# A change to a kernel

A Trainium2 kernel in Tile. Each change is traced through the code before it is run; then its result is given, and at the end why.

## The inputs

From the reference program:

~~~python
D_MODEL = 2048
BATCH = 1
SEQ = 256
DEPTH = 2
D_MIX = D_MODEL
D_SSM = D_MIX // 2
D_ATTN = D_MIX - D_SSM
SSM_GROUP = 16
N_SSM_GROUPS = D_SSM // SSM_GROUP
SSM_STATE = 64
ATTN_HEAD_DIM = 64
ATTN_V_DIM = 2 * ATTN_HEAD_DIM
N_ATTN_HEADS = D_ATTN // ATTN_V_DIM
QK_WIDTH = N_ATTN_HEADS * 2 * ATTN_HEAD_DIM
ROT_DIM = ATTN_HEAD_DIM // 4
ROPE_THETA = 500000.0
Q_BLOCK = 128
DT_MIN = 0.001
DT_MAX = 0.1
LN_EPS = 1e-5
RMS_EPS = 1e-5
DEEPNORM_ALPHA = (2.0 * DEPTH) ** 0.25
DEEPNORM_BETA = (8.0 * DEPTH) ** -0.25
PROJ_SIZES = (D_SSM, D_SSM, QK_WIDTH, QK_WIDTH, D_ATTN, D_ATTN)
D_IN_PROJ = sum(PROJ_SIZES)
PROJ_SPLITS = tuple(int(s) for s in np.cumsum(PROJ_SIZES)[:-1])
kernel_name = "hymba_s5_diffattn_deepnorm_encoder"
~~~

The reference program's inputs, by name, type and shape:

~~~text
x: float32 [1, 256, 2048]
ln_emb_g: float32 [2048]
ln_emb_b: float32 [2048]
w_in: float32 [2, 2048, 6144]
ssm_lam_re: float32 [2, 2, 64, 64]
ssm_lam_im: float32 [2, 2, 64, 64]
ssm_log_step: float32 [2, 2, 64]
ssm_b_re: float32 [2, 2, 64, 64, 16]
ssm_b_im: float32 [2, 2, 64, 64, 16]
ssm_c_re: float32 [2, 2, 64, 16, 64]
ssm_c_im: float32 [2, 2, 64, 16, 64]
ssm_d: float32 [2, 1024]
w_glu: float32 [2, 1024, 1024]
b_glu: float32 [2, 1024]
lambda_q1: float32 [2, 64]
lambda_k1: float32 [2, 64]
lambda_q2: float32 [2, 64]
lambda_k2: float32 [2, 64]
attn_norm_g: float32 [2, 128]
w_out: float32 [2, 2048, 2048]
ln_g: float32 [2, 2048]
ln_b: float32 [2, 2048]
~~~

## The kernel

This version passes the check below. Parts that the changes do not touch are left out, as marked.

~~~python
import math
from contextlib import ExitStack
import concourse.bass as bass
import concourse.tile as tile
from concourse import mybir
from concourse._compat import with_exitstack
F32 = mybir.dt.float32
F32R = mybir.dt.float32r
AF = mybir.ActivationFunctionType
ALU = mybir.AluOpType
AX = mybir.AxisListType
D = 2048
S = 256
DEPTH = 2
# ... lines 15 to 17 left out
KT = 4
EPS = 1e-5
ALPHA = (2.0 * DEPTH) ** 0.25
TWO_PI = 2.0 * math.pi
MAGIC = 12582912.0
CW1 = 6.28125
CW2 = 1.9350051879882812e-3
CW3 = 3.0199159819567529e-7
# ... lines 26 to 31 stand in the diff
    tc: tile.TileContext,
    x: bass.AP,
    ln_emb_g: bass.AP,
    ln_emb_b: bass.AP,
    w_in: bass.AP,
    ssm_lam_re: bass.AP,
# ... lines 38 to 41 left out
    ssm_c_re: bass.AP,
    ssm_c_im: bass.AP,
    ssm_d: bass.AP,
# ... lines 45 to 56 left out
):
    nc = tc.nc
    V, A, PE, GP, SY = nc.vector, nc.scalar, nc.tensor, nc.gpsimd, nc.sync
    mult, add, sub = ALU.mult, ALU.add, ALU.subtract
    sb = ctx.enter_context(tc.tile_pool(name="sb", bufs=1))
    pp = ctx.enter_context(tc.tile_pool(name="pp", bufs=1, space=bass.MemoryType.PSUM))
    def T(shape, tag, bufs=1, dt=F32):
        return sb.tile(shape, dt, tag=tag, name=tag, bufs=bufs)
    def PS(shape, tag, bufs):
        return pp.tile(shape, F32, tag=tag, name=tag, bufs=bufs)
    def tp_bank(shape):
        return PS(shape, "tp", 2)
    def ss_bank(shape):
        return PS(shape, "ss", 2)
    cst = T([128, C_W], "cst")
    SY.dma_start(cst, consts)
    ident = cst[:, C_ID:C_ID + 128]
    sel = cst[:, C_SEL:C_SEL + 64]
    eye = cst[:, C_EYE:C_EYE + 16]
    maskf = cst[:, C_MF:C_MF + 1]
    maskb = cst[:, C_MB:C_MB + 1]
    cos = cst[:, C_COS:C_COS + 256]
    sin = cst[:, C_SIN:C_SIN + 256]
    halfpi = cst[:, C_HP:C_HP + 1]
    mhalf = T([128, 2], "mhalf")
    GP.memset(mhalf, -0.5)
# ... lines 83 to 107 stand in the diff
            return
        l, kind, cb, s = jobs[i]
        src = {"in": w_in, "glu": w_glu, "out": w_out}[kind][l]
        raw = T([128, KT, 256], "raw", RAW_BUFS)
        SY.dma_start(
            raw,
            src[s * KT * 128:(s + 1) * KT * 128, cb * 256:(cb + 1) * 256].rearrange("(k p) c -> p k c", p=128),
        )
        raws[i] = raw
    def do_split(i):
        if i >= len(jobs):
            return
        raw = raws.pop(i)
        wh = T([128, KT, 256], "wh", SPLIT_AHEAD + 1, F32R)
        wl = T([128, KT, 256], "wl", SPLIT_AHEAD + 1, F32R)
        A.copy(wh, raw)
        V.tensor_tensor(wl, raw, wh.bitcast(F32), sub)
        split[i] = (wh, wl)
    def mm3(o, lh, ll, rh, rl, first, last):
# ... lines 127 to 134 stand in the diff
        SY.dma_start(gt, gsrc.unsqueeze(0).to_broadcast([128, D]))
# ... lines 136 to 142 stand in the diff
            V.bn_aggr(mv, st[:, i].rearrange("p c s -> p (c s)"))
            rstd = T([128, 1], "rstd", 2)
            GP.tensor_scalar(rstd, mv[:, 1:2], EPS, None, add)
# ... lines 146 to 155 stand in the diff
                V.scalar_tensor_tensor(r[:, i, cs], r[:, i, cs], ms[i][:, 0:1], gt[:, cs], sub, mult)
                V.scalar_tensor_tensor(r[:, i, cs], r[:, i, cs], rs[i], bt[:, cs], mult, add)
            if dst is None:
                SY.dma_start(xres[:, cs].rearrange("(i p) d -> p i d", p=128), r[:, :, cs])
                for k2 in range(2):
                    t = tp_bank([128, 2, 256])
                    for k in range(2):
# ... lines 163 to 177 stand in the diff
        for l in range(2):
            ps = slice(64 * l, 64 * l + 64)
            SY.dma_start(lr[ps].rearrange("g (d p) -> g d p", d=2), ssm_lam_re[l].rearrange("d g p -> g d p"))
            SY.dma_start(li[ps].rearrange("g (d p) -> g d p", d=2), ssm_lam_im[l].rearrange("d g p -> g d p"))
            for d in range(2):
                SY.dma_start(ls[ps, d:d + 1], ssm_log_step[l, d].unsqueeze(1))
        step = T([128, 2], "p_st")
        A.activation(step, ls, AF.Exp)
        for d in range(2):
            dsl = slice(64 * d, 64 * d + 64)
            V.tensor_scalar(zr[:, dsl], lr[:, dsl], step[:, d:d + 1], None, mult)
# ... lines 189 to 194 stand in the diff
            V.scalar_tensor_tensor(zi, n, -cw, zi, mult, add)
        V.tensor_scalar(zi, zi, 3.1415925, -3.1415925, ALU.min, ALU.max)
# ... lines 197 to 202 stand in the diff
        den = zr
        V.tensor_tensor(den, lr, lr, mult)
        V.tensor_tensor(t0, li, li, mult)
        V.tensor_tensor(den, den, t0, add)
        V.tensor_tensor(cr, nr, lr, mult)
        V.tensor_tensor(t0, ai, li, mult)
        V.tensor_tensor(cr, cr, t0, add)
# ... lines 210 to 215 stand in the diff
        def cmul(dr, di, pr, pi, qr, qi):
            V.tensor_tensor(dr, pr, qr, mult)
            V.tensor_tensor(t0, pi, qi, mult)
            V.tensor_tensor(dr, dr, t0, sub)
            V.tensor_tensor(di, pr, qi, mult)
            V.tensor_tensor(t0, pi, qr, mult)
# ... lines 222 to 235 stand in the diff
                for j in range(4):
                    PE.transpose(t[:, j, :], tab[ls_, 4 * q + j, :], ident[ls_, ls_])
                for half in range(2):
                    hs = slice(64 * half, 64 * half + 64)
# ... lines 240 to 275 stand in the diff
            t = tp_bank([128, 4, 128])
# ... lines 277 to 440 stand in the diff
        for i, src in enumerate((lambda_q1, lambda_k1, lambda_q2, lambda_k2)):
            SY.dma_start(t[:, i, :], src[l:l + 1, :].to_broadcast([128, 64]))
        tv = t.rearrange("p (m k) d -> p m k d", m=2)
        V.tensor_tensor(tv[:, :, 0, :], tv[:, :, 0, :], tv[:, :, 1, :], mult)
        s2 = T([128, 2], "ls2", 2)
        V.tensor_reduce(s2, tv[:, :, 0, :], AX.X, add)
        e2 = T([128, 2], "le2", 2)
        A.activation(e2, s2, AF.Exp)
        neg = T([128, 1], "nlam", 2)
        init = 0.8 - 0.6 * math.exp(-0.3 * l)
        V.scalar_tensor_tensor(neg, e2[:, 1:2], -init, e2[:, 0:1], add, sub)
        gs = T([128, 1], "gsc", 2)
# ... lines 453 to 529 stand in the diff
    load_gb(gt, bt, ln_emb_g, ln_emb_b)
    for i in range(RAW_BUFS):
        load(i)
    st = T([128, 2, 4, 6], "st")
    for i in range(2):
        for c in range(4):
            ln_stats(r, i, c, st)
# ... lines 537 to 653 stand in the diff
    c = np.zeros((128, C_W), f32)
    c[:, C_ID:C_ID + 128] = np.eye(128)
    for g in range(4):
        for d in range(2):
            for i in range(16):
                p = 32 * g + 16 * d + i
# ... lines 660 to 677 left out
_INS = ['x', 'ln_emb_g', 'ln_emb_b', 'w_in', 'ssm_lam_re', 'ssm_lam_im', 'ssm_log_step',
        'ssm_b_re', 'ssm_b_im', 'ssm_c_re', 'ssm_c_im', 'ssm_d', 'w_glu', 'b_glu',
        'lambda_q1', 'lambda_k1', 'lambda_q2', 'lambda_k2', 'attn_norm_g', 'w_out', 'ln_g', 'ln_b']
_OUTS = [((1, S, D), 'float32')]
def kernel(**inputs):
# ... lines 683 to 689 left out
    for name in _INS + ['consts']:
        a = _constants() if name == 'consts' else _np.ascontiguousarray(inputs[name])
        arrays[f"in_{name}_dram"] = a
        args.append(nc.dram_tensor(f"in_{name}_dram", a.shape, _mybir.dt.from_np(a.dtype), kind="ExternalInput").ap())
    for i, (shape, dtype) in enumerate(_OUTS):
        dt = _mybir.dt.from_np(_np.dtype(dtype))
        args.append(nc.dram_tensor(f"out_{i}_dram", shape, dt, kind="ExternalOutput").ap())
# ... lines 697 to 701 left out
~~~

## The check

Each version is built for the chip and then run in the instruction-level simulator with its race detector on. The run must end, and the outputs must be finite and agree with the reference within bounds. A version can fail by a data race, a semaphore race, a deadlock, NaN or inf, wrong values, a read of memory that it has not written, or a refusal by the build. The simulator fills memory that was never written with NaN and refuses most reads of bytes that still belong to an earlier tile. Tile gives a tile its slot at its first write; tiles of one tag take their slots in the order in which the code first writes them, while other ready work may be reordered; a deadlock over slots is found when the kernel is built.

## Change 1, to the kernel above

~~~diff
--- before.py
+++ after.py
@@ -26,6 +26,7 @@
 C_ID, C_SEL, C_EYE, C_MF, C_MB, C_COS, C_SIN, C_HP, C_W = 0, 128, 192, 208, 209, 210, 466, 722, 723
 RAW_BUFS = 4
 SPLIT_AHEAD = 2
+BUDGET = 1.45
 @with_exitstack
 def kernel_body(
     ctx: ExitStack,
@@ -83,25 +84,27 @@
     xv = x[0].rearrange("(k j) d -> j k d", j=4)
     ov = out[0].rearrange("(k j) d -> j k d", j=4)
     xres = tc.dram_tile([S, D], F32, name="xres")
+    rpart = tc.dram_tile([S, D], F32, name="rpart")
     u_dr = tc.dram_tile([1024, S], F32, name="u_dr")
     y_dr = tc.dram_tile([1024, S], F32, name="y_dr")
     tab_dr = tc.dram_tile([128, 5, 256], F32, name="tab_dr")
     tabs = {}
     jobs = []
     for l in range(DEPTH):
-        order = list(range(4))
+        for s in range(4):
+            jobs += [(l, "in", 0, s), (l, "in", 1, s)]
+        order = [2, 3]
         for hp in range(4):
             order += [8 + hp, 12 + hp, 16 + hp]
         order += list(range(20, 24)) + list(range(4, 8))
         for cb in order:
-            for s in range(4):
-                jobs.append((l, "in", cb, s))
+            jobs += [(l, "in", cb, s) for s in range(4)]
+        for cb in range(8):
+            jobs += [(l, "out", cb, 2), (l, "out", cb, 3)]
         for cb in range(4):
-            for s in range(2):
-                jobs.append((l, "glu", cb, s))
+            jobs += [(l, "glu", cb, 0), (l, "glu", cb, 1)]
         for cb in range(8):
-            for s in (2, 3, 0, 1):
-                jobs.append((l, "out", cb, s))
+            jobs += [(l, "out", cb, 0), (l, "out", cb, 1)]
     raws, split = {}, {}
     def load(i):
         if i >= len(jobs):
@@ -127,8 +130,19 @@
         PE.matmul(o, lhsT=lh, rhs=rh, start=first, stop=False, skip_group_check=True)
         PE.matmul(o, lhsT=lh, rhs=rl, start=False, stop=False, skip_group_check=True)
         PE.matmul(o, lhsT=ll, rhs=rh, start=False, stop=last, skip_group_check=True)
+    class Pair:
+        def __init__(self):
+            self.h = [T([128, 8, 256], f"xh{i}", 1, F32R) for i in range(1)]
+            self.l = [T([128, 8, 256], f"xl{i}", 1, F32R) for i in range(1)]
+        def more(self):
+            self.h.append(T([128, 8, 256], "xh1", 1, F32R))
+            self.l.append(T([128, 8, 256], "xl1", 1, F32R))
+        def hi(self, kt):
+            return self.h[kt // 8][:, kt % 8]
+        def lo(self, kt):
+            return self.l[kt // 8][:, kt % 8]
     def ln_tiles():
-        h = T([128, 65 * 128], "H")
+        h = T([128, 16 * 65 * 8], "H")
         r = h[:, 0:4096].rearrange("p (i d) -> p i d", i=2)
         return r, h[:, 4096:6144], h[:, 6144:8192]
     def load_gb(gt, bt, gsrc, bsrc):
@@ -136,7 +150,7 @@
         SY.dma_start(bt, bsrc.unsqueeze(0).to_broadcast([128, D]))
     def ln_stats(r, i, c, st):
         V.bn_stats(st[:, i, c, :], r[:, i, c * 512:(c + 1) * 512])
-    def ln_finish(r, gt, bt, st, dst):
+    def ln_finish(r, gt, bt, st, dst, box):
         ms, rs = [], []
         for i in range(2):
             mv = T([128, 2], "mv", 2)
@@ -146,10 +160,10 @@
             GP.tensor_tensor(rstd, rstd, mhalf[:, 0:1], ALU.pow)
             ms.append(mv)
             rs.append(rstd)
-        xh = xl = None
+        X = None
         if dst is None:
-            xh = T([128, 16, 256], "xh", 1, F32R)
-            xl = T([128, 16, 256], "xl", 1, F32R)
+            X = box[0] = Pair()
+            X.more()
         for c in range(4):
             cs = slice(c * 512, (c + 1) * 512)
             for i in range(2):
@@ -163,15 +177,16 @@
                         kt = c * 4 + k2 * 2 + k
                         for i in range(2):
                             PE.transpose(t[:, k, i * 128:(i + 1) * 128], r[:, i, kt * 128:(kt + 1) * 128], ident)
-                    ks = slice(c * 4 + k2 * 2, c * 4 + k2 * 2 + 2)
-                    A.copy(xh[:, ks, :], t)
-                    V.tensor_tensor(xl[:, ks, :], t, xh[:, ks, :].bitcast(F32), sub)
+                    kt = c * 4 + k2 * 2
+                    h, lo_ = X.h[kt // 8][:, kt % 8:kt % 8 + 2], X.l[kt // 8][:, kt % 8:kt % 8 + 2]
+                    A.copy(h, t)
+                    V.tensor_tensor(lo_, t, h.bitcast(F32), sub)
+                yield c
             else:
                 for j in range(4):
                     SY.dma_start(dst[j][:, cs], r[64 * (j % 2):64 * (j % 2) + 64, j // 2, cs])
-        return xh, xl
     def ssm_tables():
-        W = T([128, 14, 128], "a8", 3)
+        W = T([128, 14, 128], "kx")
         tab = T([128, 16, 128], "a8", 3)
         lr, li, zr, zi, n, t0, sn, cn, ar, ai, nr, cr, ci, t1 = [W[:, i, :] for i in range(14)]
         ls = T([128, 2], "p_ls")
@@ -189,6 +204,7 @@
             V.tensor_scalar(zi[:, dsl], li[:, dsl], step[:, d:d + 1], None, mult)
         mag = t1
         A.activation(mag, zr, AF.Exp)
+        yield 1.0, 1
         V.tensor_scalar(n, zi, 1.0 / TWO_PI, MAGIC, mult, add)
         V.tensor_scalar(n, n, MAGIC, None, sub)
         for cw in (CW1, CW2, CW3):
@@ -197,6 +213,7 @@
         A.activation(sn, zi, AF.Sin)
         A.activation(t0, zi, AF.Abs)
         A.activation(cn, t0, AF.Sin, bias=halfpi, scale=-1.0)
+        yield 1.0, 1
         V.tensor_tensor(ar, mag, cn, mult)
         V.tensor_tensor(ai, mag, sn, mult)
         V.tensor_scalar(nr, ar, 1.0, None, sub)
@@ -210,6 +227,7 @@
         V.tensor_tensor(ci, ai, lr, mult)
         V.tensor_tensor(t0, nr, li, mult)
         V.tensor_tensor(ci, ci, t0, sub)
+        yield 2.0, 1
         V.reciprocal(den, den)
         V.tensor_tensor(tab[:, 0, :], cr, den, mult)
         V.tensor_tensor(tab[:, 4, :], ci, den, mult)
@@ -222,14 +240,21 @@
             V.tensor_tensor(di, di, t0, add)
         for m in range(1, 4):
             cmul(tab[:, m, :], tab[:, 4 + m, :], tab[:, m - 1, :], tab[:, 3 + m, :], ar, ai)
+            yield 1.2, 1
         V.tensor_copy(tab[:, 8, :], ar)
         V.tensor_copy(tab[:, 12, :], ai)
         for m in range(1, 4):
             cmul(tab[:, 8 + m, :], tab[:, 12 + m, :], tab[:, 7 + m, :], tab[:, 11 + m, :], ar, ai)
+            yield 1.2, 1
         for l in range(2):
-            tt = T([128, 5, 256], "tab" if l == 0 else "kx")
-            tv = tt[:, 0:4, :].rearrange("p t (g j) -> p t g j", j=4)
-            lv = tt[:, 4, :].rearrange("p (v g) -> p v g", g=64)
+            if l == 0:
+                tt = T([128, 5, 256], "tab")
+                rows = [tt[:, q, :] for q in range(5)]
+            else:
+                tt = [T([128, 2, 256], "v", 2) for _ in range(2)] + [T([128, 1, 256], "sq")]
+                rows = [tt[q // 2][:, q % 2, :] for q in range(5)]
+            tv = [rows[q].rearrange("p (g j) -> p g j", j=4) for q in range(4)]
+            lv = rows[4].rearrange("p (v o r g) -> p v o r g", v=2, o=16, r=2)
             ls_ = slice(64 * l, 64 * l + 64)
             for q in range(4):
                 t = tp_bank([128, 4, 64])
@@ -240,36 +265,50 @@
                     src = t[hs].rearrange("p j g -> p g j")
                     if (half == 0) == (q < 2):
                         src = src[:, :, ::-1]
-                    A.copy(tv[hs, q], src)
+                    A.copy(tv[q][hs], src)
                 if q >= 2:
-                    for v in range(2):
-                        if q == 3 and v == 0:
-                            A.mul(lv[:, 2, :], t[:, 3, :], -1.0)
-                        else:
-                            A.copy(lv[:, 2 * (q - 2) + v, :], t[:, 3, :])
+                    src = t[:, 3, :].rearrange("p (o g) -> p o g", g=4)
+                    A.copy(lv[:, q - 2, :, 0, :], src)
+                    A.mul(lv[:, q - 2, :, 1, :], src, 1.0 if q == 2 else -1.0)
+                yield 0.0, 1
             if l == 0:
                 tabs[0] = tt
             else:
-                SY.dma_start(tab_dr, tt)
-    cz = [T([128, 2, 4, 32], f"cz{i}") for i in range(2)]
-    lt = [T([128, 4, 4, 16], f"lt{i}") for i in range(2)]
+                for q in range(3):
+                    SY.dma_start(tab_dr[:, 2 * q:min(2 * q + 2, 5)], tt[q])
+    cz = [T([128, 2, 8, 32], f"cz{i}") for i in range(2)]
+    lt = [T([128, 8, 4, 16], f"lt{i}") for i in range(1)]
     for t in cz + lt:
         GP.memset(t, 0.0)
     class Ssm:
         pass
+    ssm = {}
     def ssm_load(l):
-        z = Ssm()
-        z.l = l
-        if l == 0:
-            z.tab = tabs[0]
-        else:
-            z.tab = T([128, 5, 256], "tab")
-            SY.dma_start(z.tab, tab_dr)
-        z.B = T([128, 2, 64, 16], "bh")
-        z.C = T([128, 2, 64, 16], "c8")
+        z = ssm[l] = Ssm()
+        z.ublocks = 0
+        if l:
+            tabs[l] = T([128, 5, 256], "tab")
+            SY.dma_start(tabs[l], tab_dr)
         nat = T([128, 2, 1024], "a8", 3)
         for ri, src in enumerate((ssm_b_re, ssm_b_im)):
             SY.dma_start(nat[64 * ri:64 * ri + 64], src[l].rearrange("d g p c -> g d (p c)"))
+        cn = T([128, 2, 8, 128], "a8", 3)
+        for ri, src in enumerate((ssm_c_re, ssm_c_im)):
+            for d in range(2):
+                SY.dma_start(
+                    cn[:, ri, :, 64 * d:64 * d + 64],
+                    src[l, d].rearrange("(o g) c p -> (g c) o p", o=8),
+                )
+        z.dd = T([128, 16], "dd")
+        GP.memset(z.dd, 0.0)
+        for gi in range(4):
+            SY.dma_start(
+                z.dd[32 * gi:32 * gi + 16, :],
+                ssm_d[l].rearrange("(q g c) -> g c q", g=4, c=16)[gi],
+            )
+        yield 0.0, 2
+        z.B = T([128, 2, 64, 16], "bh")
+        z.C = T([128, 2, 64, 16], "c8")
         natv = nat.rearrange("q d (p c) -> q (d p) c", c=16)
         Bv = z.B.rearrange("p r g c -> p (r g) c")
         for q in range(4):
@@ -277,164 +316,186 @@
             for c in range(4):
                 PE.transpose(t[:, c, :], natv[:, :, 4 * q + c], ident)
             A.copy(Bv[:, :, 4 * q:4 * q + 4], t.rearrange("p c g -> p g c"))
-        yield 1.0
-        cn = T([128, 2, 8, 128], "a8", 3)
-        for ri, src in enumerate((ssm_c_re, ssm_c_im)):
-            for d in range(2):
-                SY.dma_start(
-                    cn[:, ri, :, 64 * d:64 * d + 64],
-                    src[l, d].rearrange("(o g) c p -> (g c) o p", o=8),
-                )
+            yield 0.0, 1
         Cv = z.C.rearrange("p r (o g) c -> p r o (g c)", o=8)
         for ri in range(2):
             for q in range(2):
                 t = tp_bank([128, 4, 128])
                 for o in range(4):
                     PE.transpose(t[:, o, :], cn[:, ri, 4 * q + o, :], ident)
-                if ri == 0:
-                    A.copy(Cv[:, ri, 4 * q:4 * q + 4, :], t)
-                else:
-                    A.mul(Cv[:, ri, 4 * q:4 * q + 4, :], t, -1.0)
-        z.dd = T([128, 16], "dd")
-        GP.memset(z.dd, 0.0)
-        for gi in range(4):
-            SY.dma_start(
-                z.dd[32 * gi:32 * gi + 16, :],
-                ssm_d[l].rearrange("(q g c) -> g c q", g=4, c=16)[gi],
-            )
-        ssm[l] = z
-        yield 1.0
-    ssm = {}
-    def build(z, q, tr, ti, M):
-        gs = slice(4 * q, 4 * q + 4)
-        w = T([128, 2, 4, 4, 16], "w4", 2)
-        x2 = T([128, 2, 4, 4, 16], "x2", 1)
-        for r in range(2):
-            m = M[:, r, gs, :].unsqueeze(2).to_broadcast([128, 4, 4, 16])
-            for o, a in ((w, tr), (x2, ti)):
-                t = z.tab[:, a, 16 * q:16 * q + 16].rearrange("p (g j) -> p g j", j=4)
-                V.tensor_tensor(o[:, r], t.unsqueeze(3).to_broadcast([128, 4, 4, 16]), m, mult)
-        return w, x2
-    def ssm_in(l, uT):
+                A.mul(Cv[:, ri, 4 * q:4 * q + 4, :], t, 1.0 if ri == 0 else -1.0)
+                yield 0.0, 1
+    def part(w, z, o, tr, M, m0, m1, op, r):
+        gs = slice(8 * o, 8 * o + 8)
+        x2 = T([128, 8, 4, 16], "x2")
+        for dst, a, m in ((x2, tr + 1, m1), (w[:, r], tr, m0)):
+            t = z.tab[:, a, 32 * o:32 * o + 32].rearrange("p (g j) -> p g j", j=4)
+            V.tensor_tensor(dst, t.unsqueeze(3).to_broadcast([128, 8, 4, 16]),
+                            M[:, m, gs, :].unsqueeze(2).to_broadcast([128, 8, 4, 16]), mult)
+        V.tensor_tensor(w[:, r], w[:, r], x2, op)
+    def ssm_in(l):
         z = ssm[l]
-        SY.dma_start(u_dr.rearrange("(o p) t -> p o t", p=128), uT)
-        z.U = T([128, 32, 64], "a8", 3)
-        for g2 in range(2):
-            for j in range(4):
-                SY.dma_start(
-                    z.U[64 * g2 + 16 * j:64 * g2 + 16 * j + 16],
-                    u_dr.rearrange("(q g c) (j k) -> g j c q k", g=2, c=16, j=4)[g2, j],
-                )
-        z.H = T([128, 65 * 128], "H").rearrange("p (k r g) -> p k r g", r=2, g=64)
+        z.tab = tabs[l]
+        z.H = T([128, 16 * 65 * 8], "H").rearrange("p (q k r g) -> p q k r g", q=16, r=2, g=4)
         z.kx = T([128, 16, 7, 16], "kx")
-        V.memset(z.H[:, 0], 0.0)
-        yield 0.2
-        for q in range(16):
-            w, x2 = build(z, q, 0, 1, z.B)
-            V.tensor_tensor(w[:, 0], w[:, 0], x2[:, 1], sub)
-            V.tensor_tensor(w[:, 1], w[:, 1], x2[:, 0], add)
-            yield 1.9
-            t = tp_bank([128, 2, 2, 128])
-            for ri in range(2):
-                for pr in range(2):
-                    PE.transpose(t[:, ri, pr, :], w[:, ri, 2 * pr:2 * pr + 2].rearrange("p g j c -> p (g j c)"), ident)
-            wt = T([128, 2, 2, 128], "wt", 2)
-            A.copy(wt, t)
-            gs = slice(4 * q, 4 * q + 4)
-            c_ = cz[q % 2]
-            GP.tensor_copy(c_[0:64, :, :, 0:16], z.C[0:64, :, gs, :])
-            GP.tensor_copy(c_[64:128, :, :, 16:32], z.C[64:128, :, gs, :])
+        ws = {}
+        def wt(o, ri):
+            return z.H[:, 2 * o + ri, 0:64].rearrange("p k r g -> p (k r g)").rearrange("p (a b) -> p a b", a=4)
+        def trans(o, ri):
+            t = tp_bank([128, 4, 128])
+            for pr in range(4):
+                PE.transpose(t[:, pr, :], ws[o][:, ri, 2 * pr:2 * pr + 2].rearrange("p g j c -> p (g j c)"), ident)
+            A.copy(wt(o, ri), t)
+        def kernels(o):
+            w, c_ = ws[o], cz[o % 2]
+            k_ps = tp_bank([128, 2, 64])
+            for g in range(8):
+                for ri in range(2):
+                    gi = g % 4
+                    PE.matmul(k_ps[32 * gi:32 * gi + 32, g // 4, :], lhsT=c_[:, ri, g, :],
+                              rhs=w[:, ri, g].rearrange("p j c -> p (j c)"),
+                              start=ri == 0, stop=ri == 1, tile_position=(0, 32 * gi))
+            kx = z.kx[:, 2 * o:2 * o + 2].rearrange("p q m c -> p q (m c)")
+            A.activation(kx[:, :, 0:64], k_ps, AF.Copy, scale=maskf)
+            A.activation(kx[:, :, 64:112], k_ps[:, :, 16:64], AF.Copy, scale=maskb)
+            V.scalar_tensor_tensor(kx[:, :, 48:64], k_ps[:, :, 0:16], maskb, kx[:, :, 48:64], mult, add)
+        def states(o):
+            ps = []
             for g2 in range(2):
                 rows = slice(64 * g2, 64 * g2 + 64)
-                o = ss_bank([128, 2, 2, 64])
+                s_ = ss_bank([128, 2, 4, 64])
+                ps.append(s_)
                 for ri in range(2):
-                    for pr in range(2):
-                        u = z.U[rows, 2 * q + pr, :]
+                    w = wt(o, ri)
+                    for pr in range(4):
+                        u = z.U[rows, 4 * o + pr, :]
                         for d in range(2):
                             ds = slice(64 * d, 64 * d + 64)
-                            PE.matmul(o[ds, ri, pr, :], lhsT=wt[rows, ri, pr, ds],
+                            PE.matmul(s_[ds, ri, pr, :], lhsT=w[rows, pr, ds],
                                       rhs=u if d == 0 else u[:, ::-1], start=True, stop=True)
-                g0 = 4 * q + g2
-                A.copy(z.H[:, 1:65, :, g0:g0 + 3:2].rearrange("p k r g -> p r g k"), o)
-            k_ps = tp_bank([128, 64])
-            for gi in range(4):
-                for ri in range(2):
-                    PE.matmul(k_ps[32 * gi:32 * gi + 32, :], lhsT=c_[:, ri, gi, :],
-                              rhs=w[:, ri, gi].rearrange("p j c -> p (j c)"),
-                              start=ri == 0, stop=ri == 1, tile_position=(0, 32 * gi))
-            kx = z.kx[:, q].rearrange("p m c -> p (m c)")
-            V.tensor_scalar(kx[:, 0:64], k_ps, maskf, None, mult)
-            V.tensor_scalar(kx[:, 64:112], k_ps[:, 16:64], maskb, None, mult)
-            V.scalar_tensor_tensor(kx[:, 48:64], k_ps[:, 0:16], maskb, kx[:, 48:64], mult, add)
-            V.scalar_tensor_tensor(kx[:, 48:64], eye, z.dd[:, q:q + 1], kx[:, 48:64], mult, add)
-            yield 0.8
+            for g2 in range(2):
+                for q in range(2):
+                    A.copy(z.H[:, 2 * o + q, 1:65, :, g2::2].rearrange("p k r g -> p r g k"),
+                           ps[g2][:, :, 2 * q:2 * q + 2, :])
+        done = 0
+        for o in range(10):
+            if o < 8:
+                w = ws[o] = T([128, 2, 8, 4, 16], "w4", 2)
+                part(w, z, o, 0, z.B, 0, 1, sub, 0)
+                gs = slice(8 * o, 8 * o + 8)
+                GP.tensor_copy(cz[o % 2][0:64, :, :, 0:16], z.C[0:64, :, gs, :])
+                GP.tensor_copy(cz[o % 2][64:128, :, :, 16:32], z.C[64:128, :, gs, :])
+            if 0 < o <= 8:
+                trans(o - 1, 1)
+                kernels(o - 1)
+            yield 1.8, 1
+            if o < 8:
+                part(ws[o], z, o, 0, z.B, 1, 0, add, 1)
+                trans(o, 0)
+            while done < o and done < 2 * z.ublocks:
+                states(done)
+                done += 1
+                yield 1.8 if done == 1 else 0.3, 1
+            if o == 8:
+                kd = z.kx[:, :, 3, :]
+                t = T([128, 16, 16], "x2")
+                V.tensor_tensor(t, eye.unsqueeze(1).to_broadcast([128, 16, 16]),
+                                z.dd.unsqueeze(2).to_broadcast([128, 16, 16]), mult)
+                V.tensor_tensor(kd, kd, t, add)
+            yield 1.8, 1
+        while done < 8:
+            if done < 2 * z.ublocks:
+                states(done)
+                done += 1
+            yield 0.1, 1
+        GP.memset(z.H[:, :, 0], 0.0)
     def ssm_scan(l):
         z = ssm[l]
-        lam = z.tab[:, 4, :].rearrange("p (v r g) -> p v r g", v=2, r=2)
+        lam = z.tab[:, 4, :].rearrange("p (v q e) -> p v q e", v=2, q=16)
         for s in range(1, 64):
-            h = z.H[:, s]
-            a = T([128, 2, 64], "sa", 2)
-            b = T([128, 2, 64], "sb_", 2)
-            V.tensor_tensor(a, lam[:, 0], h, mult)
-            V.tensor_tensor(b, lam[:, 1], h[:, ::-1, :], mult)
-            V.tensor_tensor(a, a, z.H[:, s + 1], add)
-            V.tensor_tensor(z.H[:, s + 1], a, b, add)
-            yield 0.85
+            h = z.H[:, :, s].rearrange("p q r g -> p q (r g)")
+            nx = z.H[:, :, s + 1]
+            a = T([128, 2, 16, 2, 4], "sa", 2)
+            V.tensor_tensor(a.rearrange("p v q r g -> p v q (r g)"), lam,
+                            h.unsqueeze(1).to_broadcast([128, 2, 16, 8]), mult)
+            V.tensor_tensor(a[:, 0], a[:, 0], nx, add)
+            V.tensor_tensor(nx, a[:, 0], a[:, 1, :, ::-1, :], add)
+            yield 0.72, 0
     def ssm_out(l):
         z = ssm[l]
-        y4 = T([128, 32, 64], "a8", 3)
-        hcs = T([128, 2, 2, 8, 64], "bh")
-        for o in range(8):
-            hc = hcs[:, o % 2]
-            go = slice(8 * o, 8 * o + 8)
-            A.copy(hc[0:64], z.H[0:64, 0:64, :, go].rearrange("p k r g -> p r g k"))
-            A.copy(hc[64:128], z.H[64:128, 0:64, :, go][:, ::-1].rearrange("p k r g -> p r g k"))
-            yp = ss_bank([128, 4, 64])
-            for q in (2 * o, 2 * o + 1):
-                w, x2 = build(z, q, 2, 3, z.C)
-                V.tensor_tensor(w[:, 0], w[:, 0], x2[:, 1], add)
-                V.tensor_tensor(w[:, 1], w[:, 1], x2[:, 0], sub)
-                lp = tp_bank([128, 4, 2, 16])
-                kx = z.kx[:, q].rearrange("p m c -> p (m c)")
-                selv = sel.rearrange("p (a b c) -> p a b c", a=2, b=2)
+        y4s = {}
+        hcs = T([128, 2, 2, 2, 4, 64], "bh")
+        z.yT = z.yh = None
+        selv = sel.rearrange("p (a b c) -> p a b c", a=2, b=2)
+        ws = {}
+        lps = {}
+        def toep(o):
+            lp = tp_bank([128, 2, 4, 2, 16])
+            for q in range(2):
+                kx = z.kx[:, 2 * o + q].rearrange("p m c -> p (m c)")
                 for j in range(4):
                     for g2 in range(2):
-                        PE.matmul(lp[64 * g2:64 * g2 + 64, j], lhsT=kx[:, 16 * (3 - j):16 * (3 - j) + 64],
+                        PE.matmul(lp[64 * g2:64 * g2 + 64, q, j], lhsT=kx[:, 16 * (3 - j):16 * (3 - j) + 64],
                                   rhs=selv[:, :, g2, :], start=True, stop=True)
-                lq = lt[q % 2]
+            for q in range(2):
                 for g2 in range(2):
                     rows = slice(64 * g2, 64 * g2 + 64)
-                    A.copy(lq[rows, g2:4:2], lp[rows].rearrange("p j g c -> p g j c"))
-                for gi in range(4):
-                    g = 4 * q + gi
-                    g2, pr = g % 2, (g // 2) % 4
-                    dst = yp[64 * g2:64 * g2 + 64, pr, :]
-                    for ri in range(2):
-                        PE.matmul(dst, lhsT=w[:, ri, gi].rearrange("p j c -> p (j c)"),
-                                  rhs=hc[:, ri, g % 8, :], start=ri == 0, stop=False)
-                    PE.matmul(dst, lhsT=lq[:, gi].rearrange("p j c -> p (j c)"),
-                              rhs=z.U[:, g // 2, :], start=False, stop=True)
-                yield 2.0
-            A.copy(y4[:, 4 * o:4 * o + 4, :], yp)
-        for g2 in range(2):
-            for j in range(4):
-                SY.dma_start(
-                    y_dr.rearrange("(q g c) (j k) -> g j c q k", g=2, c=16, j=4)[g2, j],
-                    y4[64 * g2 + 16 * j:64 * g2 + 16 * j + 16],
-                )
-        yT = T([128, 8, 256], "a8", 3)
-        SY.dma_start(yT, y_dr.rearrange("(o p) t -> p o t", p=128))
-        yh = T([128, 8, 256], "bh", 1, F32R)
-        yl = T([128, 8, 256], "c8", 1, F32R)
-        for c in range(4):
-            cs = slice(2 * c, 2 * c + 2)
-            A.activation(yT[:, cs], yT[:, cs], AF.Gelu_apprx_tanh)
-        for c in range(4):
-            cs = slice(2 * c, 2 * c + 2)
-            A.copy(yh[:, cs], yT[:, cs])
-            V.tensor_tensor(yl[:, cs], yT[:, cs], yh[:, cs].bitcast(F32), sub)
-        z.yT, z.yh, z.yl = yT, yh, yl
-        yield 0.5
+                    A.copy(lt[0][rows, 4 * q + g2:4 * q + 4:2], lp[rows, q].rearrange("p j g c -> p g j c"))
+        def outputs(o):
+            yp = ss_bank([128, 4, 64])
+            w, hc = ws[o], hcs[:, o % 2]
+            for g in range(8):
+                dst = yp[64 * (g % 2):64 * (g % 2) + 64, g // 2, :]
+                for ri in range(2):
+                    PE.matmul(dst, lhsT=w[:, ri, g].rearrange("p j c -> p (j c)"),
+                              rhs=hc[:, g // 4, ri, g % 4, :], start=ri == 0, stop=False)
+                PE.matmul(dst, lhsT=lt[0][:, g].rearrange("p j c -> p (j c)"),
+                          rhs=z.U[:, 4 * o + g // 2, :], start=False, stop=True)
+            if o % 2 == 0:
+                y4s[o // 2] = T([128, 8, 64], "ub", 2)
+            A.copy(y4s[o // 2][:, 4 * (o % 2):4 * (o % 2) + 4, :], yp)
+        yv = y_dr.rearrange("(q g c) (j k) -> g j c q k", g=2, c=16, j=4)
+        def ready(n):
+            for g2 in range(2):
+                for j in range(4):
+                    SY.dma_start(yv[g2, j][:, 8 * n:8 * n + 8], y4s[n][64 * g2 + 16 * j:64 * g2 + 16 * j + 16])
+        def load_y():
+            z.yT = T([128, 8, 256], "a8", 3)
+            for n in range(2):
+                SY.dma_start(z.yT[:, 4 * n:4 * n + 4],
+                             y_dr[512 * n:512 * n + 512].rearrange("(o p) t -> p o t", p=128))
+        def split_y():
+            z.yh = T([128, 8, 256], "bh", 1, F32R)
+            z.yl = T([128, 8, 256], "c8", 1, F32R)
+            for c in range(4):
+                cs = slice(2 * c, 2 * c + 2)
+                A.activation(z.yT[:, cs], z.yT[:, cs], AF.Gelu_apprx_tanh)
+            for c in range(4):
+                cs = slice(2 * c, 2 * c + 2)
+                A.copy(z.yh[:, cs], z.yT[:, cs])
+                V.tensor_tensor(z.yl[:, cs], z.yT[:, cs], z.yh[:, cs].bitcast(F32), sub)
+        for o in range(9):
+            if o < 8:
+                w = ws[o] = T([128, 2, 8, 4, 16], "w4", 2)
+                part(w, z, o, 2, z.C, 0, 1, add, 0)
+                for q in range(2):
+                    hc = hcs[:, o % 2, q]
+                    src = z.H[:, 2 * o + q, 0:64]
+                    A.copy(hc[0:64], src[0:64].rearrange("p k r g -> p r g k"))
+                    A.copy(hc[64:128], src[64:128, ::-1].rearrange("p k r g -> p r g k"))
+            if o > 0:
+                outputs(o - 1)
+                if o % 2 == 0:
+                    ready(o // 2 - 1)
+            yield 1.8, 1
+            if o < 8:
+                part(ws[o], z, o, 2, z.C, 1, 0, sub, 1)
+                toep(o)
+                yield 1.8, 1
+        load_y()
+        yield 0.0, 2
+        split_y()
+        yield 2.0, 0
     swap = list(range(8, 16)) + list(range(0, 8)) + list(range(16, 32))
     def lam_of(l):
         t = T([128, 4, 64], "lv", 1)
@@ -453,77 +514,111 @@
         SY.dma_start(gs, attn_norm_g[l].unsqueeze(1))
         V.tensor_scalar(gs, gs, 1.0 - init, None, mult)
         return neg, gs
-    def rotary(ps, tag):
+    def rotary(ps, tag, scale, store):
         qs = T([128, 2, 256], "qs")
-        A.copy(qs, ps)
+        A.activation(qs, ps, AF.Copy, scale=scale)
+        yield 0.0, 1
         sh = T([128, 2, 256], "sh")
-        qr = T([128, 2, 256], tag)
+        qr = store[tag] = T([128, 2, 256], tag)
         cb = cos.unsqueeze(1).to_broadcast([128, 2, 256])
         sb_ = sin.unsqueeze(1).to_broadcast([128, 2, 256])
         V.stream_shuffle(sh, qs, swap)
         V.tensor_tensor(qr, qs, cb, mult)
+        yield 1.2, 1
         V.tensor_tensor(sh, sh, sb_, mult)
         V.tensor_tensor(qr, qr, sh, add)
-        return qr
-    def attention(hp, qr, kr, v, oT, neg, gsc):
-        for h in range(2):
-            sc = PS([128, 2, 2, 256], "sc", 1)
-            for m in range(2):
-                rows = slice(64 * m, 64 * m + 64)
-                for i in range(2):
-                    PE.matmul(sc[:, m, i, :], lhsT=qr[rows, h, i * 128:(i + 1) * 128], rhs=kr[rows, h, :],
-                              start=True, stop=True)
-            mx = T([128, 4], "mx", 2)
-            V.tensor_reduce(mx, sc.rearrange("p m i k -> p (m i) k"), AX.X, ALU.max)
-            V.tensor_scalar(mx, mx, -0.125, None, mult)
-            e = T([128, 2, 2, 256], "e4")
-            sm = T([128, 4], "sm", 2)
-            for m in range(2):
-                for i in range(2):
-                    c = 2 * m + i
-                    A.activation(e[:, m, i, :], sc[:, m, i, :], AF.Exp, bias=mx[:, c:c + 1], scale=0.125,
-                                 accum_out=sm[:, c:c + 1])
-            yield 1.4
-            rc = T([128, 4], "rc", 2)
-            V.reciprocal(rc, sm)
-            V.tensor_scalar(rc[:, 2:4], rc[:, 2:4], neg, None, mult)
-            tw = tp_bank([128, 2, 256])
+        yield 1.2, 0
+    def head(hp, h, store, v, oT, neg, gsc):
+        if h:
+            yield 0.0, 3
+        qr, kr = store["qr"], store["kr"]
+        sc = PS([128, 2, 2, 256], "sc", 1)
+        for m in range(2):
+            rows = slice(64 * m, 64 * m + 64)
             for i in range(2):
-                V.tensor_scalar(e[:, 1, i, :], e[:, 1, i, :], rc[:, 2 + i:3 + i], None, mult)
-                V.scalar_tensor_tensor(e[:, 0, i, :], e[:, 0, i, :], rc[:, i:i + 1], e[:, 1, i, :], mult, add)
-                for k in range(2):
-                    PE.transpose(tw[:, k, i * 128:(i + 1) * 128], e[:, 0, i, k * 128:(k + 1) * 128], ident)
-            wT = T([128, 2, 256], "wT")
-            A.copy(wT, tw)
-            yield 1.4
-            o = ss_bank([128, 2, 128])
+                PE.matmul(sc[:, m, i, :], lhsT=qr[rows, h, i * 128:(i + 1) * 128], rhs=kr[rows, h, :],
+                          start=True, stop=True)
+        yield 0.0, 1
+        mx = T([128, 4], "mx", 2)
+        V.tensor_reduce(mx, sc.rearrange("p m i k -> p (m i) k"), AX.X, ALU.max, negate=True)
+        e = T([128, 2, 2, 256], "e4")
+        sm = T([128, 4], "sm", 2)
+        for m in range(2):
             for i in range(2):
-                for k in range(2):
-                    PE.matmul(o[:, i, :], lhsT=wT[:, k, i * 128:(i + 1) * 128], rhs=v[:, k, h * 128:(h + 1) * 128],
-                              start=k == 0, stop=k == 1)
-            ms = T([128, 2], "ms", 2)
-            sq = T([128, 2, 128], "sq")
-            for i in range(2):
-                A.activation(sq[:, i, :], o[:, i, :], AF.Square, accum_out=ms[:, i:i + 1])
-            GP.tensor_scalar(ms, ms, 1.0 / 128.0, EPS, mult, add)
-            GP.tensor_tensor(ms, ms, mhalf, ALU.pow)
-            on = T([128, 2, 128], "on")
-            t = tp_bank([128, 256])
-            for i in range(2):
-                A.activation(on[:, i, :], o[:, i, :], AF.Copy, scale=ms[:, i:i + 1])
-                PE.transpose(t[:, i * 128:(i + 1) * 128], on[:, i, :], ident)
-            V.tensor_scalar(oT[:, 2 * hp + h, :], t, gsc, None, mult)
-            yield 0.8
-    side = []
-    def pull(budget):
-        while side and budget > 0:
+                c = 2 * m + i
+                A.activation(e[:, m, i, :], sc[:, m, i, :], AF.Exp, bias=mx[:, c:c + 1], accum_out=sm[:, c:c + 1])
+        yield 1.2, 1
+        rc = T([128, 4], "rc", 2)
+        V.reciprocal(rc, sm)
+        V.scalar_tensor_tensor(rc[:, 2:4], sm[:, 0:2], neg, rc[:, 2:4], mult, mult)
+        for i in range(2):
+            V.scalar_tensor_tensor(e[:, 0, i, :], e[:, 1, i, :], rc[:, 2 + i:3 + i], e[:, 0, i, :], mult, add)
+        yield 0.9, 1
+        tw = tp_bank([128, 2, 256])
+        for i in range(2):
+            for k in range(2):
+                PE.transpose(tw[:, k, i * 128:(i + 1) * 128], e[:, 0, i, k * 128:(k + 1) * 128], ident)
+        wT = T([128, 2, 256], "wT")
+        A.copy(wT, tw)
+        yield 0.0, 1
+        o = ss_bank([128, 2, 128])
+        for i in range(2):
+            for k in range(2):
+                PE.matmul(o[:, i, :], lhsT=wT[:, k, i * 128:(i + 1) * 128], rhs=v[:, k, h * 128:(h + 1) * 128],
+                          start=k == 0, stop=k == 1)
+        ms = T([128, 2], "ms", 2)
+        sq = T([128, 2, 128], "sq")
+        for i in range(2):
+            A.activation(sq[:, i, :], o[:, i, :], AF.Square, scale=rc[:, i:i + 1], accum_out=ms[:, i:i + 1])
+        GP.tensor_scalar(ms, ms, 1.0 / 128.0, EPS, mult, add)
+        GP.tensor_tensor(ms, ms, mhalf, ALU.pow)
+        GP.tensor_tensor(ms, ms, rc[:, 0:2], mult)
+        on = T([128, 2, 128], "on")
+        for i in range(2):
+            A.activation(on[:, i, :], o[:, i, :], AF.Copy, scale=ms[:, i:i + 1])
+        yield 0.0, 1
+        t = tp_bank([128, 256])
+        for i in range(2):
+            PE.transpose(t[:, i * 128:(i + 1) * 128], on[:, i, :], ident)
+        A.activation(oT[:, 2 * hp + h, :], t, AF.Copy, scale=gsc)
+        yield 0.0, 0
+    lanes = []
+    clock = [0, 0.0]
+    class Lane:
+        def __init__(self, gen, prio, after=None):
+            self.gen, self.prio, self.at, self.done, self.after = gen, prio, 0, False, after
+            lanes.append(self)
+            lanes.sort(key=lambda a: a.prio)
+        def one(self):
             try:
-                budget -= next(side[0])
+                cost, gap = next(self.gen)
             except StopIteration:
-                side.pop(0)
-    def finish(gen):
-        while gen in side:
-            pull(1e-6)
+                self.done = True
+                lanes.remove(self)
+                return 0.0
+            self.at = clock[0] + gap
+            return cost
+        def ready(self):
+            return not self.done and self.at <= clock[0] and (self.after is None or self.after.done)
+    def side(budget):
+        clock[0] += 1
+        clock[1] = min(clock[1] + budget, budget)
+        for a in list(lanes):
+            if a.prio < 2 and a.ready():
+                clock[1] -= a.one()
+        moved = True
+        while moved and clock[1] > 0:
+            moved = False
+            for a in list(lanes):
+                if a.prio >= 2 and a.ready():
+                    clock[1] -= a.one()
+                    moved = True
+                    break
+    def finish(lane):
+        while not lane.done:
+            if lane.after is not None:
+                finish(lane.after)
+            lane.one()
     r, gt, bt = ln_tiles()
     for j in range(4):
         SY.dma_start(r[64 * (j % 2):64 * (j % 2) + 64, j // 2, :], xv[j])
@@ -537,117 +632,149 @@
     for i in range(SPLIT_AHEAD):
         do_split(i)
         load(RAW_BUFS + i)
-    xh, xl = ln_finish(r, gt, bt, st, None)
-    ssm_tables()
+    box = {}
+    ln = ln_finish(r, gt, bt, st, None, box)
     ji = 0
-    def step(fn, budget=1.0):
+    def step(fn, budget=BUDGET):
         nonlocal ji
         do_split(ji + SPLIT_AHEAD)
         load(ji + SPLIT_AHEAD + RAW_BUFS)
         wh, wl = split.pop(ji)
         fn(wh, wl)
         ji += 1
-        pull(budget)
-    def stationary(cb_steps, rh, rl, tok_major=False, budget=1.0):
-        acc = PS([128, 2, 256], "acc", 2)
-        n = cb_steps * KT
-        for s in range(cb_steps):
-            def fn(wh, wl, s=s):
-                for m in range(2):
-                    ms = slice(m * 128, (m + 1) * 128)
-                    for k in range(KT):
-                        kt = s * KT + k
-                        first, last = m == 0 and kt == 0, kt == n - 1
-                        if tok_major:
-                            mm3(acc[:, m, :], rh[:, kt, ms], rl[:, kt, ms], wh[:, k, :], wl[:, k, :], first, last)
-                        else:
-                            mm3(acc[:, m, :], wh[:, k, ms], wl[:, k, ms], rh[:, kt, :], rl[:, kt, :], first, last)
-            step(fn, budget)
+        side(budget)
+    def acc_bank():
+        return PS([128, 2, 256], "acc", 2)
+    def sub_step(acc, s, hi, lo, k0, k1, tok_major=False, budget=BUDGET):
+        def fn(wh, wl):
+            for m in range(2):
+                ms = slice(m * 128, (m + 1) * 128)
+                for k in range(KT):
+                    kt = s * KT + k
+                    first, last = m == 0 and kt == k0, kt == k1
+                    if tok_major:
+                        mm3(acc[:, m, :], hi(kt)[:, ms], lo(kt)[:, ms], wh[:, k, :], wl[:, k, :], first, last)
+                    else:
+                        mm3(acc[:, m, :], wh[:, k, ms], wl[:, k, ms], hi(kt), lo(kt), first, last)
+        step(fn, budget)
+    def block(hi, lo, n=4, tok_major=False):
+        acc = acc_bank()
+        for s in range(n):
+            sub_step(acc, s, hi, lo, 0, n * KT - 1, tok_major)
         return acc
     for l in range(DEPTH):
-        g_load = ssm_load(l)
-        side.append(g_load)
-        uT = T([128, 8, 256], "a8", 3)
-        for b in range(4):
-            acc = stationary(4, xh, xl)
-            A.copy(uT[:, 2 * b:2 * b + 2, :], acc)
-        finish(g_load)
+        next(ln)
+        X = box[0]
+        if l == 0:
+            l_load = Lane(ssm_load(0), 1)
+            l_load.one()
+            l_tab = Lane(ssm_tables(), 1)
+        else:
+            finish(l_load)
+        z = ssm[l]
+        z.U = T([128, 32, 64], "a8", 3)
+        l_in = Lane(ssm_in(l), 3, after=l_tab)
+        uview = u_dr.rearrange("(q g c) (j k) -> g j c q k", g=2, c=16, j=4)
+        def u_done(b, acc):
+            ub = T([128, 2, 256], "ub", 2)
+            A.copy(ub, acc)
+            SY.dma_start(u_dr[256 * b:256 * b + 256].rearrange("(o p) t -> p o t", p=128), ub)
+            for g2 in range(2):
+                for j in range(4):
+                    SY.dma_start(z.U[64 * g2 + 16 * j:64 * g2 + 16 * j + 16, 8 * b:8 * b + 8],
+                                 uview[g2, j][:, 8 * b:8 * b + 8])
+            z.ublocks = b + 1
+        hi, lo = X.hi, X.lo
+        acc2 = [acc_bank(), acc_bank()]
+        for s in range(4):
+            for b in range(2):
+                sub_step(acc2[b], s, hi, lo, 0, 15)
+                if s == 3:
+                    u_done(b, acc2[b])
+            next(ln, None)
+        for b in (2, 3):
+            u_done(b, block(hi, lo))
         neg, gsc = lam_of(l)
-        g_in = ssm_in(l, uT)
-        next(g_in)
-        side += [g_in, ssm_scan(l)]
+        l_scan = Lane(ssm_scan(l), 5, after=l_in)
         oT = T([128, 8, 256], "a8", 3)
-        g_out = None
+        store = {}
+        heads = []
         for hp in range(4):
-            qr = rotary(stationary(4, xh, xl, budget=1.5), "qr")
-            kr = rotary(stationary(4, xh, xl, budget=1.5), "kr")
-            acc = stationary(4, xh, xl, tok_major=True, budget=1.5)
+            acc = block(hi, lo)
+            for a in heads:
+                finish(a)
+            rq = Lane(rotary(acc, "qr", 0.125, store), 0)
+            rq.one()
+            acc = block(hi, lo)
+            finish(rq)
+            rk = Lane(rotary(acc, "kr", 1.0, store), 0)
+            rk.one()
+            acc = block(hi, lo, tok_major=True)
             v = T([128, 2, 256], "v", 2)
             A.copy(v, acc)
+            finish(rk)
             if hp == 0:
-                g_out = ssm_out(l)
-                side.append(g_out)
-            g_at = attention(hp, qr, kr, v, oT, neg, gsc)
-            side.insert(0, g_at)
-            if hp == 3:
-                pass
+                l_out = Lane(ssm_out(l), 4, after=l_scan)
+            heads = [Lane(head(hp, h, store, v, oT, neg, gsc), 1 + 0.1 * h) for h in range(2)]
         for b in range(4):
-            acc = stationary(4, xh, xl, budget=1.5)
-            if b == 0:
-                finish(g_at)
-            sg = T([128, 2, 256], "qs")
+            acc = block(hi, lo)
+            if b == 3:
+                for a in heads:
+                    finish(a)
+            sg = T([128, 2, 256], "qs" if b == 3 else "sh")
             A.activation(sg, acc, AF.Silu)
             V.tensor_tensor(oT[:, 2 * b:2 * b + 2, :], oT[:, 2 * b:2 * b + 2, :], sg, mult)
-        sgs = T([128, 8, 256], "a8", 3) if not side else None
+        sgs = T([128, 8, 256], "a8", 3)
         for b in range(4):
-            acc = stationary(4, xh, xl, budget=1.5)
-            if sgs is None:
-                finish(g_out)
-                sgs = T([128, 8, 256], "a8", 3)
+            acc = block(hi, lo)
             A.activation(sgs[:, 2 * b:2 * b + 2, :], acc, AF.Silu)
-        finish(g_out)
-        z = ssm[l]
+        M = Pair()
+        for c in range(4):
+            cs = slice(2 * c, 2 * c + 2)
+            A.copy(M.h[0][:, cs], oT[:, cs])
+            V.tensor_tensor(M.l[0][:, cs], oT[:, cs], M.h[0][:, cs].bitcast(F32), sub)
+        for cb in range(8):
+            cs = slice(cb * 256, (cb + 1) * 256)
+            xr = T([128, 2, 256], "xr", 2)
+            SY.dma_start(xr, xres[:, cs].rearrange("(i p) d -> p i d", p=128))
+            acc = acc_bank()
+            for s in (0, 1):
+                sub_step(acc, s, M.hi, M.lo, 0, 7, tok_major=True)
+            V.scalar_tensor_tensor(xr, xr, ALPHA, acc, mult, add)
+            SY.dma_start(rpart[:, cs].rearrange("(i p) d -> p i d", p=128), xr)
+        finish(l_out)
         V.tensor_tensor(sgs, sgs, z.yT, mult)
         bg = T([128, 8], "bg", 2)
         SY.dma_start(bg, b_glu[l].rearrange("(o p) -> p o", p=128))
-        mh = T([128, 16, 256], "xh", 1, F32R)
-        ml = T([128, 16, 256], "xl", 1, F32R)
-        for c in range(4):
-            cs = slice(2 * c, 2 * c + 2)
-            ms = slice(8 + 2 * c, 10 + 2 * c)
-            A.copy(mh[:, ms], oT[:, cs])
-            V.tensor_tensor(ml[:, ms], oT[:, cs], mh[:, ms].bitcast(F32), sub)
+        M.more()
         for b in range(4):
-            acc = stationary(2, z.yh, z.yl)
+            acc = block(lambda k: z.yh[:, k], lambda k: z.yl[:, k], 2)
             for m in range(2):
                 o = 2 * b + m
                 sg = T([128, 256], "sq")
                 A.activation(sg, acc[:, m, :], AF.Sigmoid, bias=bg[:, o:o + 1])
                 V.tensor_tensor(sg, sg, sgs[:, o, :], mult)
-                A.copy(mh[:, o, :], sg)
-                V.tensor_tensor(ml[:, o, :], sg, mh[:, o, :].bitcast(F32), sub)
+                A.copy(M.h[1][:, o, :], sg)
+                V.tensor_tensor(M.l[1][:, o, :], sg, M.h[1][:, o, :].bitcast(F32), sub)
         r, gt, bt = ln_tiles()
         load_gb(gt, bt, ln_g[l], ln_b[l])
         st = T([128, 2, 4, 6], "st")
+        if l + 1 < DEPTH:
+            l_load = Lane(ssm_load(l + 1), 1)
         for cb in range(8):
             cs = slice(cb * 256, (cb + 1) * 256)
             xr = T([128, 2, 256], "xr", 2)
-            SY.dma_start(xr, xres[:, cs].rearrange("(i p) d -> p i d", p=128))
-            acc = PS([128, 2, 256], "acc", 2)
-            for n, s in enumerate((2, 3, 0, 1)):
-                def fn(wh, wl, s=s, n=n):
-                    for m in range(2):
-                        ms = slice(m * 128, (m + 1) * 128)
-                        for k in range(KT):
-                            kt = s * KT + k
-                            mm3(acc[:, m, :], mh[:, kt, ms], ml[:, kt, ms], wh[:, k, :], wl[:, k, :],
-                                n == 0 and m == 0 and k == 0, n == 3 and k == KT - 1)
-                step(fn)
-            V.scalar_tensor_tensor(r[:, :, cs], xr, ALPHA, acc, mult, add)
+            SY.dma_start(xr, rpart[:, cs].rearrange("(i p) d -> p i d", p=128))
+            acc = acc_bank()
+            for s in (2, 3):
+                sub_step(acc, s, M.hi, M.lo, 8, 15, tok_major=True)
+            V.tensor_tensor(r[:, :, cs], xr, acc, add)
             if cb % 2:
                 for i in range(2):
                     ln_stats(r, i, cb // 2, st)
-        xh, xl = ln_finish(r, gt, bt, st, None if l + 1 < DEPTH else ov)
+        ln = ln_finish(r, gt, bt, st, None if l + 1 < DEPTH else ov, box)
+    for _ in ln:
+        pass
 def _constants():
     import numpy as np
     f32 = np.float32
~~~

### Trace

1. The diff, hunk by hunk.
 - Constants: `BUDGET = 1.45`.
 - Jobs: the weight stream is reordered, with "in" blocks 0 and 1 interleaved and "out" split into s=2,3 before "glu" and s=0,1 after. `rpart` DRAM tile added.
 - `Pair`: tags `xh0/xh1`, `xl0/xl1`, each [128,8,256].
 - `ln_tiles`: tag `H`, 16*65*8 = 8320 words, equal to 65*128.
 - `ln_finish`: now a generator, one yield per 512-column chunk.
 - `ssm_tables`: a generator, W under `kx`, second table under `v` and `sq`.
 - `ssm_load`: DMAs first, then transposes through `tp`.
 - `ssm_in`, `ssm_scan`, `ssm_out`: groups of 8, H as (q k r g), `ub`, `w4`, `x2`, `lt0`; transposed weights kept inside `z.H`.
 - `rotary`, `head`: lane generators; scale folded into q.
 - `Lane`, `side`, `finish`: a new trace-time scheduler.
 - Main loop: chunked first blocks, partial output in `rpart`.

2. Does the job order match the consumer? Jobs 0 to 7 are (0,s),(1,s) for s=0..3, and the loop calls `sub_step(acc2[b], ...)` for b=0,1 inside s. Then blocks 2,3, the 8/12/16+hp triples, 20 to 23, 4 to 7: the same order as the blocks. "out" with s=2,3 takes weight rows 1024 to 2047 and is consumed with kt 0..7, which is `M.h[0]`, filled from `oT`. "out" s=0,1 is consumed with kt 8..15, `M.h[1]`, filled by the GLU. Before, `mh[8..15]` held `oT`. The pairing agrees.

3. PSUM flags. `first = m == 0 and kt == k0`: one start per `acc` bank ([128,2,256] fp32 = 2048 bytes, one bank). The Trainium skill's PSUM page says a start clears the bits over the whole bank, so m=1 finds clear bits and overwrites. With k0=8, k1=15 the start is at kt=8. With the two interleaved accumulators each has its own bank. This closes.

4. Does X reach each matmul in time? `next(ln)` runs c=0, which fills kt 0..3; s=0 reads kt 0..3. `next(ln, None)` after s=0 fills 4..7, and so on; after s=2 it fills 12..15. No read precedes its writer. For the last layer `for _ in ln: pass` drives the store branch, which has no yield on its path but is still run.

5. The chunking leaves the LN tile alive longer. `r, gt, bt` are views of one tile of tag `H`, bufs 1, and c=1..3 of `ln_finish` still read and write them while steps s=0..2 are traced. The next tile of tag `H` is `z.H`, whose first write is `A.copy(wt(o, ri), t)` in `trans`. Question: can that copy be traced before the LN generator has ended?

6. Layer 0. `l_in = Lane(ssm_in(l), 3, after=l_tab)`. `l_tab` yields with gap 1: two, one more, three, three, then four per layer, 17 in all, so one resume per step and well over the 8 steps in which `ln` ends. `l_in` cannot begin before that. Layer 0 closes.

7. Layer 1. `l_tab` is the same lane, already done, so `after.done` holds at once. `finish(l_load)` empties the load lane. `l_scan`, `l_out`, heads and rotary lanes ended in layer 0. The new `l_in` has `at` = 0. During the second out loop of layer 0 only `l_load` ran, at cost 0, so `clock[1]` stands at the cap 1.45.

8. Layer 1 steps by hand.
 - Step s=0,b=0: `clock[1]` = 1.45; `l_in.one()` runs o=0's first `part`, yields 1.8; balance -0.35.
 - Step s=0,b=1: balance 1.10, lane ready; it runs the second `part` and `trans(0, 0)`: four transposes into a `tp` bank, then the copy into `z.H`. Balance -0.70.
 - Then `next(ln, None)`: c=1, which still uses the old `H` tile and two `tp` tiles.
 - Step s=1,b=0: balance 0.75; o=1: `part`, `trans(0, 1)`, `kernels(0)`. Balance -1.05.
 - Step s=1,b=1: balance 0.40; `trans(1, 0)`.
 - Then c=2, and c=3 after s=2.
 So the first write of `z.H` is traced ahead of three chunks that use the old tile.

9. Can Tile reorder out of this? The old tile's release depends on all its accessors, c=1, 2 and 3 included, so the copy of `trans(0, 0)` must wait until c=3 has run. Other ready work may pass it. The question is whether c=2 and c=3 can.

10. Tag `tp` has two slots, first written in code order: c=0's two, `trans(0,0)`, c=1's two, `trans(0,1)`, `kernels(0)`, `trans(1,0)`, c=2's two, c=3's two.
 - `trans(0,0)` takes one slot; its only reader is the copy into `z.H`, blocked, so the slot stays held.
 - c=1's two pass through the other slot in turn: PE transposes, the `A.copy` and the subtraction into X, release.
 - `trans(0,1)` takes that slot; its reader is `A.copy(wt(0, 1), t)`, also into `z.H`, also blocked.
 - `kernels(0)` asks for a third `tp` tile: no free slot. Everything behind it in the tag, c=2 and c=3 included, waits.

11. Does any line break the ring? c=2's transposes read `r` and write `tp`; they cannot be first written before `k_ps`. `k_ps` needs a slot held by `trans`. `trans` needs `H`. `H` needs c=2 and c=3. No path frees a `tp` slot without writing `z.H`, as both holders have one reader each. Engine queue order adds nothing to this; it is a cycle of slots alone.

12. Remaining places, briefly. `M = Pair()` reuses `xh0` after the last X block has been traced, and `M.more()` the same for `xh1`; both close. In layer 0, `z.U` is a fourth `a8` tile after `nat`, `cn` and `tab`; `nat` is read out in `ssm_load` lane steps that take only `tp` and `bh` slots, so it is released. `wt(o, ri)` lies in `z.H[:, 2o+ri, 0:64]`, 64*8 = 512 words, which `states(o)` reads before its own copies overwrite rows 1..64 of the same q; both g2 matmul sets precede the copies. `GP.memset(z.H[:, :, 0], 0.0)` follows all of them. The softmax bias uses `negate=True` with 0.125 folded into q, consistent with the dropped scale. `rc` is applied in the Square scale and in `ms`, so the common factor cancels as intended. No GpSimd operand lies in PSUM.

13. Weighing: steps 8 to 11 give a cycle present in the traced program itself, on every schedule that keeps the tag order: `H` waits for LN chunks 2 and 3, those wait for `tp`, and `tp` waits for copies into the new `H`. It arises in layer 1 only, as layer 0 is shielded by the table lane. Slot deadlocks are found at the build, ahead of any value check. The forecast is a deadlock.

Verdict before the run: it deadlocks (chance of passing: 6 in 100).

### Result

The version deadlocked.

~~~text
DeadlockException: Deadlock detected!
Tile w4_6960 (needed by I-6963, InstTensorTensor from kernel.py::333) is waiting for a slot of tag 'w4' (without tag= or offset=, a tile's tag is its name) of pool 'sb' (bufs=2); all of that tag's slots are held by w4_6742, w4_6838.
Tile x2_7072 (needed by I-7073, InstTensorTensor from kernel.py::333) is waiting for a slot of tag 'x2' (without tag= or offset=, a tile's tag is its name) of pool 'sb' (bufs=1); all of that tag's slots are held by x2_6961.
Tile H_6740 (needed by I-6788, InstTensorCopy from kernel.py::348) is waiting for a slot of tag 'H' (without tag= or offset=, a tile's tag is its name) of pool 'sb' (bufs=1); all of that tag's slots are held by H_6084.
Tile xr_11699 (needed by I-11700, InstDMACopy from kernel.py::739) is waiting for a slot of tag 'xr' (without tag= or offset=, a tile's tag is its name) of pool 'sb' (bufs=2); all of that tag's slots are held by xr_11440, xr_11573.
Tile tp_6851 (needed by I-6852, InstMatmult from kernel.py::355) is waiting for a slot of tag 'tp' (without tag= or offset=, a tile's tag is its name) of pool 'pp' (bufs=2); all of that tag's slots are held by tp_6783, tp_6845.
Tile wh_6993 (needed by I-6995, InstTensorCopy from kernel.py::126) is waiting for a slot of tag 'wh' (without tag= or offset=, a tile's tag is its name) of pool 'sb' (bufs=3); all of that tag's slots are held by wh_6808, wh_6871, wh_6930.
Tile raw_6997 (needed by I-6998, InstDMACopy from kernel.py::115) is waiting for a slot of tag 'raw' (without tag= or offset=, a tile's tag is its name) of pool 'sb' (bufs=4); all of that tag's slots are held by raw_6753, raw_6812, raw_6875, raw_6934.
If the tiles on a line above must be live at the same time, raise bufs= for their tag or give some of them another tag.
  line 824, in kernel: with _tile.TileContext(nc) as tc:
~~~

## Trying a fix

Steps 8 to 11 found this fault. `H_6740`, needed by the copy at line 348 in `trans`, waits for `H_6084`, the LN tile; `tp_6783` and `tp_6845` are the two `trans` banks, and `tp_6851` is `k_ps`. A repair must trace layer 1's `ssm_in` only after LN chunk 3.

~~~diff
--- before.py
+++ after.py
@@ -674,5 +674,4 @@
         z = ssm[l]
         z.U = T([128, 32, 64], "a8", 3)
-        l_in = Lane(ssm_in(l), 3, after=l_tab)
         uview = u_dr.rearrange("(q g c) (j k) -> g j c q k", g=2, c=16, j=4)
         def u_done(b, acc):
@@ -693,4 +692,5 @@
                     u_done(b, acc2[b])
             next(ln, None)
+        l_in = Lane(ssm_in(l), 3, after=l_tab)
         for b in (2, 3):
             u_done(b, block(hi, lo))
~~~

When the lane is created, `next(ln, None)` has run four times, so every use of the LN tile is traced before `trans(0, 0)`, and no new bank stands ahead of chunks 1 to 3. Layer 0 is unchanged, since `l_tab` outlasts the eight steps. No tile or byte is added. The `w4`, `x2`, `wh`, `raw` and `xr` lines should fall with the ring. A value fault or race that the build error hid remains the main risk. Chance of passing: 84 in 100.

The patched version passed the check.

The run confirms that the slot cycle is gone and that nothing behind it fails; not run on a chip. The patch cures the fault, giving up layer 1's early start of `ssm_in`, slightly more than needed: c=3 is traced after s=2, the lane comes after s=3. "must trace layer 1's `ssm_in` only after LN chunk 3" is too strong: its first `part` writes no `H`.

## Why change 1 failed

The deciding rule comes from the check's text: a tile takes its slot at its first write, and tiles of one tag are first written in code order. So a single-slot tile's last use must not depend on a slot held for its successor. In layer 0 the unfinished table lane protects these lines. The earlier kernel ran all of `ln_finish` before `ssm_in`.

On a chip. The build stops while the instructions are being ordered, so no program exists and nothing reaches a chip.

The trace in hindsight. The forecast was right, for the right cause: steps 8 to 11 decided it.

Step 10 is false in its list, "`trans(1,0)`, c=2's two, c=3's two". At s=2,b=0 the balance is -1.40 + 1.45 = 0.05, above zero, so o=2 runs `trans(1, 1)` and `kernels(1)` between c=2 and c=3. The message's third `w4` tile, `w4_6960`, likely belongs to that o=2. The cycle does not depend on it, since `kernels(0)` already stops c=2.

The result settles the question of step 9: c=2 and c=3 cannot both pass. The patched version passed with the other changes of step 12 kept.

To carry over. When a function that reads a single-slot tile is turned into a generator, check in every layer whether another lane can trace the first write of that tag's next tile before the last chunk, and whether blocked copies hold the PSUM slots those chunks need. A lane's `after` guard that is already done in a later layer protects only the first.
